# Two-layer hybrid encoder with three attention branches and a gated feed-forward

A Trainium2 kernel in Tile, and a series of changes to it. Each change is traced through the code, then its result is given.

Each of the two layers runs `mixer` and then `ffn`: a norm is transposed, modulated and split into a high and a low F32R part in `hT`, projected block by block, used by three attention branches, gated, summed into `y` and multiplied by `w_out`. A list `plan` fixes the order of the weight loads; `more_loads` issues them on the sync queue, and `pump` splits each `raw` tile of a weight item into pieces that `get` hands to the matmuls. Python generators in `queue`, `active` and `urgent` are advanced by `beat` between matmuls, so attention work is emitted in the gaps of the projections. TensorE accumulates in the PSUM tiles of tags `g` and `x`, while ScalarE and VectorE evacuate them. Slots and semaphores follow from the order in which the code emits reads and writes of each tile.

## The inputs

The reference program's inputs, by name, type and shape:

~~~text
x: float32 [1, 256, 1024]
c: float32 [1, 1024]
positions: int32 [1, 256]
ada_w: float32 [2, 1024, 6144]
ada_b: float32 [2, 6144]
norm1_g: float32 [2, 1024]
w_in: float32 [2, 1024, 6733]
b_in: float32 [2, 6733]
rel_bias: float32 [2, 5, 257]
w_branch: float32 [2, 1024, 1024]
w_out: float32 [2, 1024, 1024]
norm2_g: float32 [2, 1024]
w_ffn_in: float32 [2, 1024, 5632]
w_ffn_out: float32 [2, 2816, 1024]
final_g: float32 [1024]
~~~

## The kernel

This version passes the check below.

~~~python
import math
from contextlib import ExitStack
import numpy as np
import concourse.bass as bass
import concourse.tile as tile
from concourse import mybir
from concourse._compat import with_exitstack
from concourse.masks import make_identity
F32 = mybir.dt.float32
F32R = mybir.dt.float32r
I32 = mybir.dt.int32
AF = mybir.ActivationFunctionType
OP = mybir.AluOpType
PSUM = bass.MemoryType.PSUM
P = 128
D = 1024
S = 256
T = 2
DEPTH = 2
KT = D // P
HD = 64
FFN = 2816
FKT = FFN // P
W_A, W_BC = 384, 320
H_A, H_BC = 6, 5
IN_WIDTH = 6733
EPS = 1e-6
TOPK = 64
ROT, HALF = 16, 8
MASKED = -1e30
NOT_ADMITTED = -3.0e38
TAKEN = -3.3e38
O_QA, O_KA, O_VA, O_QI, O_KI = 0, 384, 768, 1152, 1664
O_B, O_C, O_F, O_G = 1736, 2696, 3656, 3661
def _span(*pairs):
    return np.concatenate([np.arange(o, o + n) for o, n in pairs])
IN_BLOCKS = [
    ("qi", _span((O_QI, 512))),
    ("kwv", _span((O_KI, 72), (O_VA, W_A))),
    ("qa", _span((O_QA, W_A))),
    ("ka", _span((O_KA, W_A))),
    ("fb", _span((O_B, 256), (O_B + W_BC, 256))),
    ("f4", _span((O_B + 256, 64), (O_C + 256, 64), (O_B + W_BC + 256, 64), (O_C + W_BC + 256, 64))),
    ("vb", _span((O_B + 2 * W_BC, W_BC))),
    ("fc", _span((O_C, 256), (O_C + W_BC, 256))),
    ("vf", _span((O_C + 2 * W_BC, 326))),
] + [(f"g{j}", _span((O_G + 512 * j, 512))) for j in range(6)]
BY_FEATURE = [n for n, _ in IN_BLOCKS if n[0] in "fg"]
BCOL, BROW = {}, {}
for _n, _c in IN_BLOCKS:
    if _n in BY_FEATURE:
        BCOL[_n] = sum(len(c) for m, c in IN_BLOCKS if m in BCOL) // P
    else:
        BROW[_n] = sum(len(c) for m, c in IN_BLOCKS if m in BROW)
N_BCOL = sum(len(c) for m, c in IN_BLOCKS if m in BCOL) // P
N_BROW = sum(len(c) for m, c in IN_BLOCKS if m in BROW)
FFN_BLOCKS = [(o, min(512, FFN - o)) for o in range(0, FFN, 512)]
FFN_OUT_UNITS = [(k0, 4, cb) for k0 in range(0, FKT - 6, 4) for cb in range(2)] + [
    (k0, n, cb) for cb in range(2) for k0, n in ((FKT - 6, 4), (FKT - 2, 2))]
ADA_ORDER = ["sc1", "sh1", "g1", "sc2", "sh2", "g2"]
ADA_COL = {"sh1": 0, "sc1": 1, "g1": 2, "sh2": 3, "sc2": 4, "g2": 5}
BRANCH_ROWS = [(0, W_A), (W_A, W_BC), (W_A + W_BC, W_BC)]
def _in_offsets():
    off, out = 0, []
    for _, cols in IN_BLOCKS:
        out.append(off)
        off += D * len(cols)
    return out, off
IN_OFF, IN_SIZE = _in_offsets()
@with_exitstack
def hybrid_encoder(ctx: ExitStack, tc: tile.TileContext, a):
    nc = tc.nc
    RAW_BUFS, SPLIT_BUFS = 4, 6
    const = ctx.enter_context(tc.tile_pool(name="const", bufs=1))
    mods = ctx.enter_context(tc.tile_pool(name="mods", bufs=2))
    rows = ctx.enter_context(tc.tile_pool(name="rows", bufs=1))
    rawp = ctx.enter_context(tc.tile_pool(name="rawp", bufs=RAW_BUFS))
    splitp = ctx.enter_context(tc.tile_pool(name="splitp", bufs=SPLIT_BUFS))
    work = ctx.enter_context(tc.tile_pool(name="work", bufs=2))
    small = ctx.enter_context(tc.tile_pool(name="small", bufs=4))
    psum = ctx.enter_context(tc.tile_pool(name="psum", bufs=1, space=PSUM))
    def ps_gemm(w):
        return psum.tile([P, 512], F32, tag="g", name="ps_g", bufs=4)[:, :w]
    def ps_x():
        return psum.tile([P, 512], F32, tag="x", name="ps_x", bufs=4)
    def flat(src, off, dims):
        return bass.AP(tensor=src.tensor, offset=src.offset + off, ap=dims)
    plan = []
    st_load, st_item, st_piece = [0], [0], [0]
    raws, ready = {}, []
    pieces_out, pieces_done = [0], [0]
    def emit_load(i):
        it = plan[i]
        if it[0] == "w":
            _, src, off, nk, w = it
        else:
            _, l, name, q = it
            src, nk, w = a["ada_w"], 4, 512
            off = ((l * 6 + ADA_ORDER.index(name)) * 4 + q) * P * 2048
        raw = rawp.tile([P, 4 * 512], F32, tag="raw", name="raw")
        nc.sync.dma_start(raw[:, :nk * w], flat(src, off, [[nk * w, P], [1, nk * w]]))
        raws[i] = raw
    raw_free = [0]
    def more_loads():
        while st_load[0] < len(plan) and st_load[0] < raw_free[0] + RAW_BUFS:
            emit_load(st_load[0])
            st_load[0] += 1
    def pump(limit=99):
        more_loads()
        while limit > 0 and st_item[0] < st_load[0] and pieces_out[0] - pieces_done[0] < SPLIT_BUFS:
            i = st_item[0]
            it = plan[i]
            limit -= 1
            if it[0] == "w":
                _, src, off, nk, w = it
                k = st_piece[0]
                n = min(2, nk - k)
                hi = splitp.tile([P, 2 * 512], F32R, tag="whi", name="whi")[:, :n * w]
                lo = splitp.tile([P, 2 * 512], F32R, tag="wlo", name="wlo")[:, :n * w]
                r = raws[i][:, k * w:(k + n) * w]
                nc.scalar.activation(hi, r, AF.Copy)
                nc.vector.tensor_sub(lo, r, hi.bitcast(F32))
                ready.append((hi.rearrange("p (k w) -> p k w", w=w), lo.rearrange("p (k w) -> p k w", w=w), n))
                pieces_out[0] += 1
                st_piece[0] = k + n
                if st_piece[0] < nk:
                    continue
                st_piece[0] = 0
                raw_free[0] += 1
            else:
                spawn(ada_mac(*it[1:], raws[i]))
            del raws[i]
            st_item[0] += 1
            more_loads()
    def get():
        while not ready:
            pump(1)
            if not ready:
                advance(urgent)
        return ready.pop(0)
    def done(n=1, more=True):
        pieces_done[0] += n
        if more:
            pump()
    WINDOW = 3
    clock = [0.0]
    queue, active, urgent = [], [], []
    def advance(gens):
        for e in list(gens):
            if clock[0] >= e[1]:
                try:
                    e[1] = clock[0] + next(e[0])
                except StopIteration:
                    gens.remove(e)
    def beat(ns):
        clock[0] += ns
        advance(urgent)
        while len(active) < WINDOW and queue and not (queue[0] is None and active):
            g = queue.pop(0)
            if g is not None:
                active.append([g, clock[0]])
        advance(active)
    def spawn(g, first=0.0):
        urgent.append([g, clock[0] + first])
    def drain(flag=None):
        while (queue or active or urgent) if flag is None else not flag():
            beat(1000.0)
    posi = const.tile([P, T], I32, name="posi")
    nc.scalar.dma_start(posi, a["posT"])
    cond = const.tile([P, D], F32, name="cond")
    nc.scalar.dma_start(cond, flat(a["c"], 0, [[0, P], [1, D]]))
    x_sb = []
    for t in range(T):
        xt = const.tile([P, D], F32, name=f"x{t}")
        nc.scalar.dma_start(xt, a["x"][t * P:(t + 1) * P, :])
        x_sb.append(xt)
    nc.scalar.activation(cond, cond, AF.Silu)
    ident = const.tile([P, P], F32, name="ident")
    make_identity(nc, ident)
    adab = const.tile([P, DEPTH, 6, KT], F32, name="adab")
    nc.gpsimd.dma_start(adab, a["ada_bT"])
    ngain = const.tile([P, DEPTH, 2, KT], F32, name="ngain")
    nc.gpsimd.dma_start(ngain, a["norm_gT"])
    bcol = const.tile([P, DEPTH, N_BCOL], F32, name="bcol")
    nc.gpsimd.dma_start(bcol, a["b_col"])
    ones = const.tile([P, P], F32, name="ones")
    nc.vector.memset(ones, 1.0)
    neghalf = const.tile([P, 1], F32, name="neghalf")
    nc.vector.memset(neghalf, -0.5)
    tri = const.tile([P, P], F32, name="tri")
    causal = const.tile([P, 384], F32, name="causal")
    halfpi = const.tile([P, 1], F32, name="halfpi")
    cc = const.tile([P, T, ROT], F32, name="cc")
    sn = const.tile([P, T, HALF], F32, name="sn")
    nsn = const.tile([P, T, HALF], F32, name="nsn")
    def more_constants():
        nc.gpsimd.affine_select(out=tri, in_=ones, compare_op=OP.is_ge, fill=0.0, base=0,
                                pattern=[[1, P]], channel_multiplier=-1)
        nc.vector.memset(causal, 0.0)
        for o in (0, 256):
            nc.gpsimd.affine_select(out=causal[:, o:o + P], in_=causal[:, o:o + P], compare_op=OP.is_ge,
                                    fill=-MASKED, base=0, pattern=[[-1, P]], channel_multiplier=1)
    def rope_tables():
        nc.vector.memset(halfpi, math.pi / 2)
        inv = small.tile([P, HALF], F32, name="inv", bufs=1)
        for i in range(HALF):
            f = float(np.float32(500000.0) ** (np.float32(-2 * i) / np.float32(ROT)))
            nc.vector.memset(inv[:, i:i + 1], f)
        posf = small.tile([P, T], F32, name="posf", bufs=1)
        nc.vector.tensor_copy(posf, posi)
        r = small.tile([P, T, HALF], F32, name="ang", bufs=1)
        for t in range(T):
            nc.vector.tensor_scalar(r[:, t], inv, posf[:, t:t + 1], None, op0=OP.mult)
        magic = 12582912.0
        k = small.tile([P, T, HALF], F32, name="kk", bufs=1)
        kh = small.tile([P, T, HALF], F32, name="kh", bufs=1)
        nc.vector.tensor_scalar(k, r, 1.0 / (2 * math.pi), magic, op0=OP.mult, op1=OP.add)
        nc.vector.tensor_scalar(k, k, -magic, None, op0=OP.add)
        nc.vector.tensor_scalar(kh, k, 2.0 ** -11, magic, op0=OP.mult, op1=OP.add)
        nc.vector.tensor_scalar(kh, kh, -magic, 2.0 ** 11, op0=OP.add, op1=OP.mult)
        nc.vector.tensor_sub(k, k, kh)
        rest, e = 2 * math.pi, -9
        for i in range(4):
            part = rest if i == 3 else math.floor(rest / 2.0 ** e) * 2.0 ** e
            rest -= part
            e -= 12
            for kk in (kh, k):
                nc.vector.scalar_tensor_tensor(r, kk, -float(np.float32(part)), r, op0=OP.mult, op1=OP.add)
        nc.vector.tensor_scalar(r, r, -3.1415925, 3.1415925, op0=OP.max, op1=OP.min)
        nc.scalar.activation(sn, r, AF.Sin)
        nc.vector.scalar_tensor_tensor(r, r, -1.0, r, op0=OP.mult, op1=OP.max)
        nc.scalar.activation(cc[:, :, :HALF], r, AF.Sin, bias=halfpi, scale=-1.0)
        nc.vector.tensor_copy(cc[:, :, HALF:], cc[:, :, :HALF])
        nc.vector.tensor_scalar(nsn, sn, -1.0, None, op0=OP.mult)
    def mm3(ps, lh, ll, wh, wl, start, stop):
        nc.tensor.matmul(ps, lh, wh, start=start, stop=False)
        nc.tensor.matmul(ps, lh, wl, start=False, stop=False)
        nc.tensor.matmul(ps, ll, wh, start=False, stop=stop)
    hT = [const.tile([P, T, KT, P], F32R, name=f"hT{i}") for i in range(2)]
    def evac_split(ps, hi, lo):
        nc.scalar.activation(hi, ps, AF.Copy)
        nc.vector.tensor_sub(lo, ps, hi.bitcast(F32))
    mod, q_done = {}, [0]
    def ada_mac(l, name, q, r):
        if q == 0:
            mod[l, name] = mods.tile([P, KT], F32, tag="m" + name, name="m" + name)
        m = mod[l, name][:, 2 * q:2 * q + 2]
        for j in range(2):
            wj = r[:, j * D:(j + 1) * D]
            nc.vector.tensor_tensor_reduce(out=wj, in0=wj, in1=cond, scale=1.0, scalar=0.0, op0=OP.mult,
                                           op1=OP.add, accum_out=m[:, j:j + 1])
            if j == 0:
                yield 0
        raw_free[0] += 1
        more_loads()
        nc.vector.tensor_add(m, m, adab[:, l, ADA_COL[name], 2 * q:2 * q + 2])
        if name[:2] == "sc":
            which = int(name[2]) - 1
            nc.vector.scalar_tensor_tensor(m, m, 1.0, ngain[:, l, which, 2 * q:2 * q + 2],
                                           op0=OP.add, op1=OP.mult)
        if (l, name) == (0, "sh1"):
            q_done[0] = q + 1
        if name[0] == "g" and q % 2:
            yield 3000
            if q == 1:
                mod[l, name + "row"] = rows.tile([P, D], F32, tag="grow", name="grow")
            ps = ps_x()
            for j in range(4):
                k = 2 * q - 2 + j
                nc.tensor.transpose(ps[:, j * P:(j + 1) * P], mod[l, name][:, k:k + 1].to_broadcast([P, P]), ident)
            nc.scalar.copy(mod[l, name + "row"][:, (q - 1) * 256:(q + 1) * 256], ps)
    class Norm:
        def __init__(self, t, l=None, which=None):
            self.t, self.l, self.which = t, l, which
            self.sq = small.tile([P, 2], F32, name="sq")
            self.xn = work.tile([P, D], F32, tag="xn", name="xn")
        def square(self, cb):
            cs = slice(cb * 512, (cb + 1) * 512)
            nc.scalar.activation(self.xn[:, cs], x_sb[self.t][:, cs], AF.Square, accum_out=self.sq[:, cb:cb + 1])
        def rstd(self):
            v = small.tile([P, 1], F32, name="var")
            nc.gpsimd.tensor_tensor(v, self.sq[:, 0:1], self.sq[:, 1:2], op=OP.add)
            nc.gpsimd.tensor_scalar(v, v, 1.0 / D, EPS, op0=OP.mult, op1=OP.add)
            self.rs = small.tile([P, 1], F32, name="rs")
            nc.gpsimd.tensor_tensor(self.rs, v, neghalf, op=OP.pow)
        def scale(self, on_act=False):
            if on_act:
                nc.scalar.activation(self.xn, x_sb[self.t], AF.Copy, scale=self.rs)
            else:
                nc.vector.tensor_scalar(self.xn, x_sb[self.t], self.rs, None, op0=OP.mult)
        def transpose(self, g):
            ps = ps_x()
            for j in range(4):
                kt = g * 4 + j
                nc.tensor.transpose(ps[:, j * P:(j + 1) * P], self.xn[:, kt * P:(kt + 1) * P], ident)
            return ps
        def modulate(self, g, ps, on_act, h=None, part=(0, 4)):
            sc, sh = mod[self.l, f"sc{self.which}"], mod[self.l, f"sh{self.which}"]
            if h is None:
                h = work.tile([P, 512], F32, tag="h32", name="h32")
            for j in range(*part):
                kt = g * 4 + j
                js = slice(j * P, (j + 1) * P)
                if on_act:
                    nc.scalar.activation(h[:, js], ps[:, js], AF.Identity, bias=sh[:, kt:kt + 1],
                                         scale=sc[:, kt:kt + 1])
                else:
                    nc.vector.tensor_scalar(h[:, js], ps[:, js], sc[:, kt:kt + 1], sh[:, kt:kt + 1],
                                            op0=OP.mult, op1=OP.add)
            return h
        def split(self, g, h, part=(0, 4)):
            hi, lo = [v[:, self.t, g * 4 + part[0]:g * 4 + part[1], :].rearrange("p k q -> p (k q)") for v in hT]
            h = h[:, part[0] * P:part[1] * P]
            nc.scalar.activation(hi, h, AF.Copy)
            nc.vector.tensor_sub(lo, h, hi.bitcast(F32))
        def to_hT(self):
            ps = [self.transpose(g) for g in range(2)]
            h = [self.modulate(g, ps[g], g == 0) for g in range(2)]
            for g in range(2):
                self.split(g, h[g])
    def piece_mm(ps, t, kt0, pc, last, act=hT, beats=True):
        wh, wl, n = pc
        for k in range(n):
            kt = kt0 + k
            for tt in ((0, 1) if t is None else (t,)):
                mm3(ps[tt], act[0][:, tt, kt, :], act[1][:, tt, kt, :], wh[:, k], wl[:, k],
                    start=(kt == 0), stop=(kt == last))
            if beats:
                beat((3 if t is not None else 6) * wh.shape[2] * 0.42)
    def block(w):
        ps = [ps_gemm(w) for _ in range(T)]
        for p in range(4):
            piece_mm(ps, None, 2 * p, get(), KT - 1)
            done()
        return ps
    def mm3_T(ps, f, wh, wl, ah, al, start, stop):
        c = slice(f * P, (f + 1) * P)
        first = start and f % 2 == 0
        nc.tensor.matmul(ps, wh[:, c], ah, start=first, stop=False, skip_group_check=True)
        nc.tensor.matmul(ps, wh[:, c], al, start=False, stop=False, skip_group_check=True)
        nc.tensor.matmul(ps, wl[:, c], ah, start=False, stop=stop, skip_group_check=True)
    def block_T(w):
        ps = [ps_gemm(512) for _ in range(w // 256)]
        for p in range(4):
            wh, wl, n = get()
            for f in range(w // P):
                for k in range(n):
                    kt = 2 * p + k
                    mm3_T(ps[f // 2][:, (f % 2) * S:(f % 2 + 1) * S], f, wh[:, k], wl[:, k],
                          hT[0][:, :, kt, :], hT[1][:, :, kt, :], kt == 0, kt == KT - 1)
                beat(6 * 107)
            done()
        return ps
    def residual(l, name, t, cb, ps):
        g = mod[l, name + "row"][:, cb * 512:(cb + 1) * 512]
        xs = x_sb[t][:, cb * 512:(cb + 1) * 512]
        tmp = work.tile([P, 512], F32, tag="h32", name="tmp")
        nc.vector.tensor_mul(tmp, ps, g)
        nc.vector.tensor_add(xs, xs, tmp)
    def closing(l, name, pso, pcs, k0, last, act, norms, first_w):
        def run(t, cb):
            kt = k0
            for pc in pcs[cb]:
                piece_mm({t: pso[t, cb]}, t, kt, pc, last, act)
                kt += pc[2]
        run(0, 0)
        residual(l, name, 0, 0, pso[0, 0])
        norms[0].square(0)
        run(0, 1)
        residual(l, name, 0, 1, pso[0, 1])
        norms[0].square(1)
        norms[0].rstd()
        if first_w is None:
            norms[0].finish()
        else:
            norms[0].scale()
        run(1, 0)
        done(len(pcs[0]), False)
        residual(l, name, 1, 0, pso[1, 0])
        norms[1].square(0)
        if first_w is None:
            run(1, 1)
            residual(l, name, 1, 1, pso[1, 1])
            norms[1].square(1)
            norms[1].rstd()
            norms[1].finish()
            return None
        norms[0].to_hT()
        pump()
        run(1, 1)
        residual(l, name, 1, 1, pso[1, 1])
        norms[1].square(1)
        norms[1].rstd()
        norms[1].scale()
        done(len(pcs[1]), False)
        ps = [ps_gemm(first_w) for _ in range(T)]
        held = []
        for p in range(4):
            held.append(get())
            piece_mm(ps, 0, 2 * p, held[p], KT - 1, beats=False)
            if p == 2:
                norms[1].to_hT()
                pump()
        for p in range(4):
            piece_mm(ps, 1, 2 * p, held[p], KT - 1)
            done()
        return ps
    def mixer(l, ap, first):
        st = {}
        y = [work.tile([P, D], F32, tag="xn", name=f"y{i}") for i in range(2)]
        def bias_row(name, w):
            if name in BY_FEATURE:
                return None
            b = work.tile([P, 512], F32, tag="brow", name="bias")[:, :w]
            nc.gpsimd.dma_start(b, flat(a["b_row"], l * N_BROW + BROW[name], [[0, P], [1, w]]))
            return b
        def rope(view, t):
            H = view.shape[1]
            xr = view[:, :, 0:ROT]
            ta = ap.tile([P, 8, ROT], F32, tag="ra", name="ra")[:, :H]
            tb = ap.tile([P, 8, ROT], F32, tag="rb", name="rb")[:, :H]
            def bc(v):
                return v[:, None, :].to_broadcast([P, H, v.shape[1]])
            nc.gpsimd.tensor_tensor(ta, xr, bc(cc[:, t]), op=OP.mult)
            nc.gpsimd.tensor_tensor(tb[:, :, :HALF], xr[:, :, HALF:], bc(nsn[:, t]), op=OP.mult)
            nc.gpsimd.tensor_tensor(tb[:, :, HALF:], xr[:, :, :HALF], bc(sn[:, t]), op=OP.mult)
            nc.gpsimd.tensor_tensor(xr, ta, tb, op=OP.add)
        def to_pairs(src, width, dst, scale):
            n = -(-width // P)
            for p0 in range(0, n, 2):
                m = min(2, n - p0)
                ps = ps_x()
                for j in range(m):
                    c = (p0 + j) * P
                    w = min(P, width - c)
                    for t in range(T):
                        nc.tensor.transpose(ps[:w, j * S + t * P:j * S + (t + 1) * P], src[t][:, c:c + w], ident)
                full = [j for j in range(m) if (p0 + j + 1) * P <= width]
                if full:
                    f = len(full)
                    nc.scalar.activation(dst[:, p0:p0 + f, :].rearrange("p a b -> p (a b)"), ps[:, :f * S],
                                         AF.Copy, scale=scale)
                if len(full) < m:
                    w = width - (p0 + m - 1) * P
                    nc.scalar.activation(dst[:w, p0 + m - 1, :], ps[:w, (m - 1) * S:m * S], AF.Copy, scale=scale)
                yield 1000
        def biased(ps, w, b):
            out = []
            for t in range(T):
                pr = ap.tile([P, 512], F32, tag="pr", name="pr", bufs=4)
                nc.vector.tensor_add(pr[:, :w], ps[t], b)
                out.append(pr)
            return out
        def heads(v, H):
            return v.rearrange("p (h d) -> p h d", d=HD)
        def evac(name, w, ps, b):
            if name == "qi":
                pr = biased(ps, w, b)
                for t in range(T):
                    rope(heads(pr[t][:, :512], 8), t)
                yield 6000
                st["qi"] = ap.tile([P, 5, S], F32, tag="qiW", name="qiT", bufs=1)[:, :4]
                yield from to_pairs(pr, 512, st["qi"], 1.0)
            elif name == "kwv":
                kk = []
                st["wi"] = ap.tile([P, T, 8], F32, name="wi", bufs=1)
                st["va"] = ap.tile([P, T, W_A], F32, name="va", bufs=1)
                for t in range(T):
                    pr = ap.tile([P, P], F32, tag="k2", name="k2")
                    nc.vector.tensor_add(pr[:, :72], ps[t][:, :72], b[:, :72])
                    nc.vector.tensor_scalar(st["wi"][:, t], pr[:, HD:HD + 8], 8 ** -0.5 * 64 ** -0.5, None,
                                            op0=OP.mult)
                    rope(heads(pr[:, :HD], 1), t)
                    nc.gpsimd.tensor_copy(pr[:, HD:], pr[:, :HD])
                    kk.append(pr)
                for t in range(T):
                    nc.vector.tensor_add(st["va"][:, t], ps[t][:, 72:], b[:, 72:])
                yield 5000
                st["ki"] = ap.tile([P, 1, S], F32, name="kiT", bufs=1)
                yield from to_pairs(kk, P, st["ki"], 1.0)
            elif name in ("qa", "ka"):
                pr = biased(ps, w, b)
                for t in range(T):
                    rope(heads(pr[t][:, :W_A], H_A), t)
                yield 6000
                dst = ap.tile([P, 3, S], F32, name=name[0] + "aT", bufs=1)
                yield from to_pairs(pr, w, dst, 0.125 if name[0] == "q" else 1.0)
                st[name] = dst
            elif name in ("vb", "vf"):
                v = ap.tile([P, T, w], F32, name="v_" + name, bufs=1)
                for t in range(T):
                    nc.vector.tensor_add(v[:, t], ps[t], b)
                st[name] = v
            elif name[0] == "f":
                n = len(ps)
                dst = [ap.tile([P, 3 - n, S] if n == 1 else [P, 2, S], F32, name=f"{name}_{i}", bufs=1) for i in range(n)]
                for f in range(2 * n):
                    q = f < n
                    nc.scalar.activation(dst[f // 2][:, f % 2, :], ps[f // 2][:, (f % 2) * S:(f % 2 + 1) * S],
                                         AF.Identity, bias=bcol[:, l, BCOL[name] + f:BCOL[name] + f + 1],
                                         scale=0.125 if q else 1.0)
                if name == "f4":
                    st["q4"], st["k4"] = dst[0][:, 0], dst[0][:, 1]
                else:
                    st["q" + name[1]], st["k" + name[1]] = dst
            else:
                g = []
                for i in range(2):
                    gt = ap.tile([P, 512], F32, tag="gate", name="gate", bufs=4)
                    for f in range(2):
                        c = BCOL[name] + 2 * i + f
                        nc.scalar.activation(gt[:, f * S:(f + 1) * S], ps[i][:, f * S:(f + 1) * S], AF.Tanh,
                                             bias=bcol[:, l, c:c + 1], scale=0.5)
                    g.append(gt)
                st[name] = g
            return
            yield 0
        def scores(q, k):
            ps = ps_x()
            nc.tensor.matmul(ps[:, 0:P], q[:, 0:P], k[:, 0:P], start=True, stop=True)
            nc.tensor.matmul(ps[:, P:3 * P], q[:, P:S], k, start=True, stop=True)
            return ps
        def operands(br, h):
            r = slice((h % 2) * HD, (h % 2) * HD + HD)
            if br > 0 and h == 4:
                r = slice((br - 1) * HD, br * HD)
                return st["q4"][r], st["k4"][r]
            return st["q" + "abc"[br]][r, h // 2, :], st["k" + "abc"[br]][r, h // 2, :]
        REG = [slice(0, P), slice(P, 3 * P)]
        def idx_head(h):
            if h == 0:
                st["sc"] = ap.tile([P, 384], F32, name="sc", bufs=1)
            sc = st["sc"]
            r = slice((h % 2) * HD, (h % 2) * HD + HD)
            ps = scores(st["qi"][r, h // 2, :], st["ki"][r, 0, :])
            re = ap.tile([P, 384], F32, tag="lg", name="re", bufs=WINDOW)
            nc.scalar.activation(re, ps[:, :384], AF.Relu)
            yield 2000
            for t in range(T):
                w = st["wi"][:, t, h:h + 1]
                if h == 0:
                    nc.vector.tensor_scalar(sc[:, REG[t]], re[:, REG[t]], w, None, op0=OP.mult)
                else:
                    nc.vector.scalar_tensor_tensor(sc[:, REG[t]], re[:, REG[t]], w, sc[:, REG[t]],
                                                   op0=OP.mult, op1=OP.add)
        def topk(t):
            sc = st["sc"]
            if t == 0:
                st["ma"] = sc
                nc.gpsimd.memset(sc[0:HD, HD:P], NOT_ADMITTED)
                nc.gpsimd.memset(sc[0:HD, P + 192:P + 256], NOT_ADMITTED)
                yield 1500
            for i in range(TOPK // 8):
                m8 = small.tile([P, 8], F32, name="m8")
                nc.vector.max(out=m8, in_=sc[:, REG[t]])
                nc.vector.match_replace(out=sc[:, REG[t]], in_to_replace=m8, in_values=sc[:, REG[t]],
                                        imm_value=TAKEN)
                if i % 2:
                    yield 1500
            nc.vector.tensor_scalar(st["ma"][:, REG[t]], sc[:, REG[t]], (NOT_ADMITTED + TAKEN) / 2, MASKED,
                                    op0=OP.is_gt, op1=OP.mult)
        def load_rel():
            st["rel"] = ap.tile([P, H_BC, S], F32, tag="qiW", name="relW", bufs=1)
            nc.gpsimd.dma_start(st["rel"], flat(a["relW"], l * P * H_BC * S, [[H_BC * S, P], [1, H_BC * S]]))
            nc.gpsimd.memset(st["rel"][0:HD, :, 192:256], MASKED)
            yield 0
        def forget():
            f = ap.tile([P, T, H_BC], F32, name="fl", bufs=1)
            nc.vector.tensor_copy(f, st["vf"][:, :, W_BC:W_BC + H_BC])
            ab = ap.tile([P, T, H_BC], F32, name="fa", bufs=1)
            nc.vector.scalar_tensor_tensor(ab, f, -1.0, f, op0=OP.mult, op1=OP.max)
            nc.scalar.activation(ab, ab, AF.Exp, scale=-1.0)
            nc.scalar.activation(ab, ab, AF.Ln, bias=1.0)
            yield 6000
            nc.vector.scalar_tensor_tensor(f, f, 0.0, ab, op0=OP.min, op1=OP.subtract)
            yield 3000
            ps = ps_x()
            nc.tensor.matmul(ps[:, 0:H_BC], tri, f[:, 0], start=True, stop=True)
            nc.tensor.matmul(ps[:, 8:8 + H_BC], ones, f[:, 0], start=True, stop=False)
            nc.tensor.matmul(ps[:, 8:8 + H_BC], tri, f[:, 1], start=False, stop=True)
            F = ap.tile([P, T, H_BC], F32, name="F", bufs=1)
            nc.vector.tensor_copy(F, ps[:, 0:16].rearrange("p (t h) -> p t h", t=T)[:, :, :H_BC])
            st["F"] = F
            yield 3000
        def forget_bias(h, b):
            F = st["F"]
            ps = ps_x()
            for t in range(T):
                nc.tensor.transpose(ps[:, t * P:(t + 1) * P], F[:, t, h:h + 1].to_broadcast([P, P]), ident)
            nc.vector.scalar_tensor_tensor(b[:, REG[0]], ps[:, 0:P], F[:, 0, h:h + 1], causal[:, REG[0]],
                                           op0=OP.subtract, op1=OP.add)
            nc.vector.scalar_tensor_tensor(b[:, REG[1]], ps[:, 0:S], F[:, 1, h:h + 1], causal[:, REG[1]],
                                           op0=OP.subtract, op1=OP.add)
        def head(br, h):
            q, k = operands(br, h)
            v = st[("va", "vb", "vf")[br]]
            if br == 0:
                bias = [st["ma"][:, REG[0]], st["ma"][:, REG[1]]]
            elif br == 1:
                bias = [st["rel"][:, h, P:S], st["rel"][:, h, :]]
            if h == 0:
                st["o", br] = ap.tile([P, T, W_A], F32, tag="o", name="o")
            o = st["o", br]
            lg = ap.tile([P, 384], F32, tag="lg", name="lg", bufs=WINDOW)
            if br == 2:
                forget_bias(h, lg)
                bias = [lg[:, REG[0]], lg[:, REG[1]]]
            ps = scores(q, k)
            mx = small.tile([P, T], F32, name="mx")
            sm = small.tile([P, T], F32, name="sm")
            for t in range(T):
                nc.vector.tensor_tensor_reduce(out=lg[:, REG[t]], in0=ps[:, REG[t]], in1=bias[t], scale=1.0,
                                               scalar=-3.0e38, op0=OP.subtract if br == 2 else OP.add, op1=OP.max,
                                               accum_out=mx[:, t:t + 1])
            nc.vector.tensor_scalar(mx, mx, -1.0, None, op0=OP.mult)
            for t in range(T):
                nc.scalar.activation(lg[:, REG[t]], lg[:, REG[t]], AF.Exp, bias=mx[:, t:t + 1],
                                     accum_out=sm[:, t:t + 1])
            yield 4000
            pt = ps_x()
            for i in range(3):
                nc.tensor.transpose(pt[:, i * P:(i + 1) * P], lg[:, i * P:(i + 1) * P], ident)
            pT = lg
            nc.scalar.activation(pT, pt[:, :384], AF.Copy, scale=0.5)
            nc.vector.reciprocal(sm, sm)
            yield 2500
            vs = slice(h * HD, (h + 1) * HD)
            nc.tensor.matmul(pt[:, 384:448], pT[:, 0:P], v[:, 0, vs], start=True, stop=True)
            nc.tensor.matmul(pt[:, 448:512], pT[:, P:2 * P], v[:, 0, vs], start=True, stop=False)
            nc.tensor.matmul(pt[:, 448:512], pT[:, 2 * P:], v[:, 1, vs], start=False, stop=True)
            nc.vector.tensor_mul(o[:, :, vs], pt[:, 384:512].rearrange("p (t d) -> p t d", t=T),
                                 sm[:, :, None].to_broadcast([P, T, HD]))
        def finish(br):
            yield 2500
            while br > 0 and ("done", br - 1) not in st:
                yield 0
            o = st["o", br]
            width = W_A if br == 0 else W_BC
            oh = ap.tile([P, 3, S], F32R, tag="oh", name="oh", bufs=1)
            ol = ap.tile([P, 3, S], F32R, tag="ol", name="ol", bufs=1)
            for c in range(3):
                w = min(P, width - c * P)
                ps = ps_x()
                for t in range(T):
                    nc.tensor.transpose(ps[:w, t * P:(t + 1) * P], o[:, t, c * P:c * P + w], ident)
                evac_split(ps[:w, :S], oh[:w, c], ol[:w, c])
                yield 500
            st["oT", br] = (oh, ol)
        def split_y(cb, i):
            f0 = cb * 4 + 2 * i
            yv = y[cb][:, i * 512:(i + 1) * 512].rearrange("p (f t q) -> p t f q", f=2, t=T)
            hi, lo = [v[:, :, f0:f0 + 2, :] for v in hT]
            nc.scalar.activation(hi, yv, AF.Copy)
            nc.vector.tensor_sub(lo, yv, hi.bitcast(F32))
        def branch(br, cb):
            oh, ol = st["oT", br]
            width = W_A if br == 0 else W_BC
            g = st[f"g{br * 2 + cb}"]
            ps = [ps_gemm(512) for _ in range(2)]
            pcs = [get(), get()]
            for f in range(4):
                for c in range(3):
                    wh, wl, _ = pcs[c // 2]
                    w = min(P, width - c * P)
                    mm3_T(ps[f // 2][:, (f % 2) * S:(f % 2 + 1) * S], f, wh[:w, c % 2], wl[:w, c % 2],
                          oh[:w, c], ol[:w, c], c == 0, c == 2)
                if f % 2:
                    i = f // 2
                    yi = y[cb][:, i * 512:(i + 1) * 512]
                    if br == 0:
                        nc.vector.scalar_tensor_tensor(yi, g[i], 1.0, ps[i], op0=OP.add, op1=OP.mult)
                    else:
                        nc.vector.scalar_tensor_tensor(g[i], g[i], 1.0, ps[i], op0=OP.add, op1=OP.mult)
                        nc.vector.tensor_add(yi, yi, g[i])
                    if (br, cb) == (2, 1):
                        split_y(1, i)
                beat(9 * 107)
            done(2)
        at = {
            "kwv": [None] + [(idx_head, h) for h in range(8)] + [None, (topk, 0), (topk, 1)],
            "ka": [None, (load_rel,)] + [(head, 0, h) for h in range(6)] + [None, (finish, 0)],
            "vb": [None] + [(head, 1, h) for h in range(5)] + [None, (finish, 1)],
            "vf": [None, (forget,), None] + [(head, 2, h) for h in range(5)] + [None, (finish, 2)],
        }
        bias = {0: bias_row(IN_BLOCKS[0][0], len(IN_BLOCKS[0][1]))}
        def later(f, args):
            if f is finish:
                spawn(finish(*args))
                return
            yield from f(*args)
        for i, (name, cols) in enumerate(IN_BLOCKS):
            w = len(cols)
            if name == "g5":
                drain(lambda: ("oT", 2) in st and "g4" in st)
                branch(2, 0)
            if i + 1 < len(IN_BLOCKS):
                bias[i + 1] = bias_row(IN_BLOCKS[i + 1][0], len(IN_BLOCKS[i + 1][1]))
            if first:
                ps = first.pop(0)
            else:
                ps = block_T(w) if name in BY_FEATURE else block(w)
            e = evac(name, w, ps, bias.pop(i))
            d = next(e, None)
            if d is not None:
                spawn(e, d)
            if name == "g5":
                for j in range(2):
                    split_y(0, j)
            if name in at:
                queue.append(wait_for([u[0] for u in urgent]))
                queue.extend(None if q is None else later(q[0], q[1:]) for q in at[name])
            if name in ("g1", "g3"):
                br = int(name[1]) // 2
                drain(lambda: ("oT", br) in st and f"g{br * 2 + 1}" in st)
                branch(br, 0)
                branch(br, 1)
                st["done", br] = True
        drain(lambda: "g5" in st)
        branch(2, 1)
        drain()
        pso = {}
        pcs = {0: [], 1: []}
        for kg in range(2):
            for cb in range(2):
                for p in range(2):
                    pc = get()
                    if kg == 1:
                        pcs[cb].append(pc)
                        continue
                    if p == 0:
                        pso[0, cb], pso[1, cb] = ps_gemm(512), ps_gemm(512)
                    piece_mm({t: pso[t, cb] for t in range(T)}, None, 2 * p, pc, KT - 1)
                    done()
        drain()
        norms = [Norm(t, l, 2) for t in range(T)]
        return closing(l, "g1", pso, pcs, 4, KT - 1, hT, norms, FFN_BLOCKS[0][1])
    def wait_for(gens):
        while any(g is u[0] for g in gens for u in urgent):
            yield 0
    def ffn(l, fp, first, next_w, norms_of):
        aT = [fp.tile([P, FKT, S], F32R, name=f"aT{i}", bufs=1) for i in range(2)]
        aV = [v.rearrange("p k (t q) -> p t k q", t=T) for v in aT]
        def act(k0, n, sg):
            yield 4000
            for t in range(T):
                pt = ps_x()
                for j in range(n):
                    nc.tensor.transpose(pt[:, j * P:(j + 1) * P], sg[t][:, j * P:(j + 1) * P], ident)
                evac_split(pt[:, :n * P].rearrange("p (k q) -> p k q", q=P), aV[0][:, t, k0:k0 + n],
                           aV[1][:, t, k0:k0 + n])
                yield 1000
        def silu(ps):
            out = []
            for p in ps:
                g = fp.tile([P, 512], F32, tag="sg", name="sg", bufs=4)
                nc.scalar.activation(g, p, AF.Silu)
                out.append(g)
            return out
        for c0, w in FFN_BLOCKS:
            k0 = c0 // P
            if first:
                sg = silu(first.pop(0))
                psu = block(w)
                for t in range(T):
                    nc.vector.tensor_mul(sg[t], sg[t], psu[t])
                e = act(k0, w // P, sg)
                spawn(e, next(e))
                continue
            sg = silu(block_T(w))
            psu = block_T(w)
            for i, g in enumerate(sg):
                nc.vector.tensor_mul(g, g, psu[i])
                hi, lo = [v[:, k0 + 2 * i:k0 + 2 * i + 2, :].rearrange("p k q -> p (k q)") for v in aT]
                nc.scalar.activation(hi, g, AF.Copy)
                nc.vector.tensor_sub(lo, g, hi.bitcast(F32))
        pso = {}
        pcs = {0: [], 1: []}
        for k0, nk, cb in FFN_OUT_UNITS:
            for p in range(0, nk, 2):
                pc = get()
                if k0 >= FKT - 6:
                    pcs[cb].append(pc)
                    continue
                if k0 == 0 and p == 0:
                    pso[0, cb], pso[1, cb] = ps_gemm(512), ps_gemm(512)
                piece_mm({t: pso[t, cb] for t in range(T)}, None, k0 + p, pc, FKT - 1, aV)
                done()
        drain()
        return closing(l, "g2", pso, pcs, FKT - 6, FKT - 1, aV, norms_of(), next_w)
    def ada_items(l, names):
        return [("ada", l, n, q) for n in names for q in range(4)]
    def mix(ws, adas, skip):
        out, n = [], len(ws)
        todo = list(adas)
        for i, w in enumerate(ws):
            out.append(w)
            want = len(adas) * (i + 1 - skip) // max(1, n - 2 * skip)
            while todo and len(adas) - len(todo) < want:
                out.append(todo.pop(0))
        return out + todo
    def in_unit(l, i, kg):
        w = len(IN_BLOCKS[i][1])
        return ("w", a["w_in"], l * IN_SIZE + IN_OFF[i] + kg * P * 4 * w, 4, w)
    def mixer_units(l):
        ws = []
        for i, (name, _) in enumerate(IN_BLOCKS):
            ws += [in_unit(l, i, kg) for kg in range(2)]
            brs = {"g1": [(0, 0), (0, 1)], "g3": [(1, 0), (1, 1)], "g4": [(2, 0)], "g5": [(2, 1)]}.get(name, [])
            ws += [("w", a["w_branch"], ((l * 3 + br) * 2 + cb) * P * 1536, 3, 512) for br, cb in brs]
        ws += [("w", a["w_out"], (l * 4 + cb * 2 + kg) * P * 2048, 4, 512) for kg in range(2) for cb in range(2)]
        return ws
    def ffn_units(l):
        ws, off = [], l * 2 * D * FFN
        for _, w in FFN_BLOCKS:
            for _ in range(2):
                ws += [("w", a["w_ffn_in"], off + kg * P * 4 * w, 4, w) for kg in range(2)]
                off += D * w
        off = l * FFN * D
        for k0, nk, cb in FFN_OUT_UNITS:
            ws.append(("w", a["w_ffn_out"], off + k0 * P * D + cb * nk * P * 512, nk, 512))
        return ws
    ws = mixer_units(0)
    ada = [[("ada", 0, n, q) for n in ("sc1", "sh1")] for q in range(4)]
    plan += ada[0] + [ws[0]] + ada[1] + [ws[2]] + ada[2] + [ws[1]] + ada[3] + [ws[3]]
    plan += mix(ws[4:], ada_items(0, ["g1", "sc2", "sh2"]), 4)
    plan += mix(ffn_units(0), ada_items(0, ["g2"]) + ada_items(1, ["sc1", "sh1"]), 4)
    plan += mix(mixer_units(1), ada_items(1, ["g1", "sc2", "sh2"]), 4)
    plan += mix(ffn_units(1), ada_items(1, ["g2"]), 4)
    class Final(Norm):
        def finish(self):
            for cb in range(2):
                cs = slice(cb * 512, (cb + 1) * 512)
                nc.vector.scalar_tensor_tensor(self.xn[:, cs], x_sb[self.t][:, cs], self.rs, gain[:, cs],
                                               op0=OP.mult, op1=OP.mult)
                nc.sync.dma_start(a["out"][self.t * P:(self.t + 1) * P, cs], self.xn[:, cs])
        def scale(self):
            pass
    nc.vector.tensor_scalar(bcol[:, :, BCOL["g0"]:], bcol[:, :, BCOL["g0"]:], 0.5, None, op0=OP.mult)
    for f in ("fb", "fc"):
        nc.vector.tensor_scalar(bcol[:, :, BCOL[f]:BCOL[f] + 2], bcol[:, :, BCOL[f]:BCOL[f] + 2], 0.125, None,
                                op0=OP.mult)
    nc.vector.tensor_scalar(bcol[:, :, BCOL["f4"]:BCOL["f4"] + 1], bcol[:, :, BCOL["f4"]:BCOL["f4"] + 1], 0.125,
                            None, op0=OP.mult)
    rope_tables()
    norms = [Norm(t, 0, 1) for t in range(T)]
    xps = {}
    for t in range(T):
        for cb in range(2):
            norms[t].square(cb)
        norms[t].rstd()
        norms[t].scale(on_act=True)
        for g in range(2):
            xps[t, g] = norms[t].transpose(g)
    more_constants()
    first = [[ps_gemm(len(IN_BLOCKS[i][1])) for _ in range(T)] for i in range(2)]
    hs, held = {}, [[], []]
    for q in range(4):
        g, two = q // 2, ((q % 2) * 2, (q % 2) * 2 + 2)
        while (0, f"sh1") not in mod or q_done[0] <= q:
            pump(1)
            advance(urgent)
        for t in range(T):
            if q % 2 == 0:
                hs[t] = None
            hs[t] = norms[t].modulate(g, xps[t, g], t == 0, hs[t], two)
        for t in range(T):
            norms[t].split(g, hs[t], two)
        if q % 2 == 0:
            for i in range(2):
                held[i] = [get(), get()]
        for i in range(2):
            piece_mm(first[i], None, 2 * q, held[i][q % 2], KT - 1, beats=q == 3)
        if q % 2:
            done(4, q == 3)
    for l in range(DEPTH):
        with tc.tile_pool(name=f"mix{l}", bufs=2) as ap:
            ps = mixer(l, ap, first)
        first = [ps]
        last = l + 1 == DEPTH
        with tc.tile_pool(name=f"ffn{l}", bufs=2) as fp:
            if last:
                gain = fp.tile([P, D], F32, name="gain", bufs=1)
                nc.gpsimd.dma_start(gain, flat(a["final_g"], 0, [[0, P], [1, D]]))
                ffn(l, fp, first, None, lambda: [Final(t) for t in range(T)])
            else:
                ps = ffn(l, fp, first, len(IN_BLOCKS[0][1]), lambda: [Norm(t, l + 1, 1) for t in range(T)])
                first = [ps]
def _blocks(w, cols):
    out = []
    for c0, n in cols:
        b = w[:, c0:c0 + n].reshape(-1, P, n)
        for k0 in range(0, b.shape[0], 4):
            out.append(b[k0:k0 + 4].transpose(1, 0, 2).ravel())
    return np.concatenate(out)
def _layout(i):
    i = {k: np.asarray(v) for k, v in i.items()}
    a = {}
    a["x"] = np.ascontiguousarray(i["x"].reshape(S, D))
    a["c"] = np.ascontiguousarray(i["c"].reshape(D))
    a["posT"] = np.ascontiguousarray(i["positions"].reshape(T, P).T.astype(np.int32))
    halves = [(0, 512), (512, 512)]
    a["ada_w"] = np.concatenate([
        i["ada_w"][l][:, ADA_COL[n] * D:(ADA_COL[n] + 1) * D].reshape(D, 4, 2, P).transpose(1, 3, 2, 0).ravel()
        for l in range(DEPTH) for n in ADA_ORDER])
    ab = i["ada_b"].reshape(DEPTH, 6, KT, P)
    a["ada_bT"] = np.ascontiguousarray(ab.transpose(3, 0, 1, 2))
    ng = np.stack([i["norm1_g"], i["norm2_g"]], axis=1).reshape(DEPTH, 2, KT, P)
    a["norm_gT"] = np.ascontiguousarray(ng.transpose(3, 0, 1, 2))
    a["w_in"] = np.concatenate([np.concatenate([_blocks(i["w_in"][l][:, c], [(0, len(c))]) for _, c in IN_BLOCKS]) for l in range(DEPTH)])
    a["b_row"] = np.concatenate([i["b_in"][l][c] for l in range(DEPTH) for n, c in IN_BLOCKS if n in BROW])
    bc = np.concatenate([i["b_in"][:, c] for n, c in IN_BLOCKS if n in BCOL], axis=1)
    a["b_col"] = np.ascontiguousarray(bc.reshape(DEPTH, N_BCOL, P).transpose(2, 0, 1))
    where = np.clip(P + np.arange(P)[:, None] - np.arange(S)[None, :], -P, P) + P
    a["relW"] = np.ascontiguousarray(i["rel_bias"][:, :, where].transpose(0, 2, 1, 3)).ravel()
    br = []
    for l in range(DEPTH):
        for r0, n in BRANCH_ROWS:
            w = i["w_branch"][l, r0:r0 + n]
            if n < W_A:
                w = np.concatenate([w, np.zeros((W_A - n, D), w.dtype)])
            br.append(_blocks(w, halves))
    a["w_branch"] = np.concatenate(br)
    a["w_out"] = np.concatenate([_blocks(i["w_out"][l], halves) for l in range(DEPTH)])
    a["w_ffn_in"] = np.concatenate([
        _blocks(i["w_ffn_in"][l], [(o + h * FFN, w) for o, w in FFN_BLOCKS for h in range(2)])
        for l in range(DEPTH)])
    fo = []
    for l in range(DEPTH):
        for k0 in range(0, FFN, 512):
            fo.append(_blocks(i["w_ffn_out"][l, k0:k0 + 512], halves))
    a["w_ffn_out"] = np.concatenate(fo)
    a["final_g"] = np.ascontiguousarray(i["final_g"])
    return a
def kernel(**inputs):
    import concourse.bacc as bacc
    from concourse.bass_utils import run_bass_kernel_spmd
    arrays = _layout(inputs)
    nc = bacc.Bacc("TRN2", target_bir_lowering=False, num_devices=1)
    aps = {k: nc.dram_tensor(f"in_{k}_dram", v.shape, mybir.dt.from_np(v.dtype), kind="ExternalInput").ap()
           for k, v in arrays.items()}
    aps["out"] = nc.dram_tensor("out_0_dram", (S, D), F32, kind="ExternalOutput").ap()
    with tile.TileContext(nc) as tc:
        hybrid_encoder(tc, aps)
    r = run_bass_kernel_spmd(nc, [{f"in_{k}_dram": v for k, v in arrays.items()}], core_ids=[0])
    return r.results[0]["out_0_dram"].reshape(1, S, D)
~~~

## The check

Each version is built for the chip and then run in the instruction-level simulator with its race detector on. The run must end, and the outputs must be finite and agree with the reference within bounds. A version can fail by a data race (a PSUM bank conflict among them), a semaphore race, a deadlock, NaN or inf, wrong values, a read of memory that it has not written, or a refusal by the build. The simulator fills memory that was never written with NaN and refuses most reads of bytes that still belong to an earlier tile. Tile gives a tile its slot at its first write; tiles of one tag take their slots in the order in which the code first writes them, while other ready work may be reordered; a deadlock over slots is found when the kernel is built.

## Change 1, to the kernel above

~~~diff
--- before.py
+++ after.py
@@ -646,12 +646,6 @@
                 evac_split(ps[:w, :S], oh[:w, c], ol[:w, c])
                 yield 500
             st["oT", br] = (oh, ol)
-        def split_y(cb, i):
-            f0 = cb * 4 + 2 * i
-            yv = y[cb][:, i * 512:(i + 1) * 512].rearrange("p (f t q) -> p t f q", f=2, t=T)
-            hi, lo = [v[:, :, f0:f0 + 2, :] for v in hT]
-            nc.scalar.activation(hi, yv, AF.Copy)
-            nc.vector.tensor_sub(lo, yv, hi.bitcast(F32))
         def branch(br, cb):
             oh, ol = st["oT", br]
             width = W_A if br == 0 else W_BC
@@ -672,8 +666,12 @@
                     else:
                         nc.vector.scalar_tensor_tensor(g[i], g[i], 1.0, ps[i], op0=OP.add, op1=OP.mult)
                         nc.vector.tensor_add(yi, yi, g[i])
-                    if (br, cb) == (2, 1):
-                        split_y(1, i)
+                    if br == 2:
+                        f0 = cb * 4 + 2 * i
+                        yv = yi.rearrange("p (f t q) -> p f t q", f=2, t=T)
+                        hi, lo = [v[:, :, f0:f0 + 2, :].rearrange("p t f q -> p f t q") for v in hT]
+                        nc.scalar.activation(hi, yv, AF.Copy)
+                        nc.vector.tensor_sub(lo, yv, hi.bitcast(F32))
                 beat(9 * 107)
             done(2)
         at = {
@@ -703,9 +701,6 @@
             d = next(e, None)
             if d is not None:
                 spawn(e, d)
-            if name == "g5":
-                for j in range(2):
-                    split_y(0, j)
             if name in at:
                 queue.append(wait_for([u[0] for u in urgent]))
                 queue.extend(None if q is None else later(q[0], q[1:]) for q in at[name])
~~~

The change inlines `split_y` into `branch`, so that for `br == 2` both column halves of `y` are split into `hT` right after they are summed, and drops the separate calls after block `g5`. Two things are to be checked: whether every read of `hT` by `block_T` for `g5` precedes these writes, and whether the rearranged `hi`, `lo` and `yv` views pair the same elements as before.

In the iteration for `g5` the loop runs `branch(2, 0)` first and only then `ps = block_T(w) if name in BY_FEATURE else block(w)`. With `br == 2` and `cb == 0`, `f0` is 0 for `i = 0` and 2 for `i = 1`, so the new lines write `hT` slices 0 to 3. The `block_T` that follows reads `hT[0][:, :, kt, :]` and `hT[1][:, :, kt, :]` for `kt` 0 to 7. Those reads are emitted after the writes and depend on them. Four of the eight contraction slices of `g5` therefore hold the split of `y[0]` in place of the modulated norm.

`mm3_T` puts feature tile `f`, token tile `t`, token `q` of a half at column `f * 256 + t * 128 + q`. `yv` is indexed in that order, and `rearrange("p t f q -> p f t q")` gives `hi` and `lo` the same order, so the pairing is right.

The wrong sums pass through `AF.Tanh` into `st["g5"]`. `branch(2, 1)` scales its product by them, so `y[1]` is wrong in both layers, and so is the output.

Verdict: it gives wrong values.

Result: the version gave wrong values.

~~~text
output 0 (1, 256, 1024): relative error 4.991e-01 (under 2e-2 is asked for); farthest at (0, 115, 889): 3.254533052444458 for -2.58849835395813
~~~

## Change 2, to the kernel above

~~~diff
--- before.py
+++ after.py
@@ -599,7 +599,7 @@
             elif br == 1:
                 bias = [st["rel"][:, h, P:S], st["rel"][:, h, :]]
             if h == 0:
-                st["o", br] = ap.tile([P, T, W_A], F32, tag="o", name="o")
+                st["o", br] = ap.tile([P, T, W_A], F32, tag="o", name="o",bufs=3)
             o = st["o", br]
             lg = ap.tile([P, 384], F32, tag="lg", name="lg", bufs=WINDOW)
             if br == 2:
~~~

The change requests three buffers instead of the pool's default two for the tiles of tag `o` in `head`. Two things are to be checked: whether the `mix` pool with one more `[P, T, W_A]` slot still fits in SBUF beside the other pools, and whether each `finish` reads only columns of `st["o", br]` that the heads of its own branch have written.

Per partition, the pools that live for the whole kernel take about 133.5 KiB: `const` 32.1, `rawp` 4 × 8 = 32, `splitp` 2 × 6 × 4 = 48, `work` 16, and `rows`, `mods` and `small` 5.4. With two `o` slots the `mix` pool takes about 67.3 KiB. One slot is 2 × 384 × 4 = 3072 bytes, so the third brings the sum to about 203.8 KiB. The Trainium skill's page "SBUF — State Buffer" gives about 208 KiB usable, so the pool fits. The `ffn` pool opens after the `mix` block has closed.

Head `h` writes `o[:, :, vs]`, columns `h * HD` to `h * HD + 63` of both token tiles. Six heads of branch 0 fill 384 columns; five heads of branches 1 and 2 fill 320. `finish` takes `w = min(P, width - c * P)`: 128, 128, 128 for `W_A` and 128, 128, 64 for `W_BC`, which are exactly those columns. The `None` in front of `(finish, br)` is popped only when `active` is empty, so every head has emitted its writes. The key `("o", br)` keeps each branch on its own tile.

Verdict: it passes the check.

Result: the version passed the check.

## Change 3, to the kernel above

~~~diff
--- before.py
+++ after.py
@@ -703,9 +703,6 @@
             d = next(e, None)
             if d is not None:
                 spawn(e, d)
-            if name == "g5":
-                for j in range(2):
-                    split_y(0, j)
             if name in at:
                 queue.append(wait_for([u[0] for u in urgent]))
                 queue.extend(None if q is None else later(q[0], q[1:]) for q in at[name])
~~~

The change removes the loop that calls `split_y(0, j)` for both halves after block `g5` has been evacuated. Two things are to be checked: whether `hT` slices 0 to 3 hold the split of `y[0]` when the `w_out` products read them, and whether the `split_y(1, i)` calls in `branch` write `hT` only after the last read by `block_T` for `g5`.

All eight `hT` slices receive the modulated norm from `split`, and the projection blocks read it from there. The remaining call, `split_y(1, i)`, has `f0 = cb * 4 + 2 * i`, that is 4 and 6, so it overwrites slices 4 to 7 with `y[1]`. The latest writes of slices 0 to 3 are still those of the norm. The `w_out` loop with `kg == 0` calls `piece_mm` with `2 * p` for `p` 0 and 1 and the default `act=hT`, so it reads `kt` 0 to 3. The first 512 rows of `w_out` are therefore multiplied by the normalised input, and `y[0]` never enters the sum. `closing` starts at `k0` 4 and adds the `y[1]` half correctly.

`branch(2, 1)` stands after the block loop and after `drain(lambda: "g5" in st)`. `st["g5"]` is made from the sums of that `block_T`, whose reads of `hT` are all emitted earlier, so the writes of slices 4 to 7 are ordered behind them. This place holds.

`residual` adds the mixed sum to `x_sb` in both layers, so the output values are wrong.

Verdict: it gives wrong values.

Result: the version gave wrong values.

~~~text
output 0 (1, 256, 1024): relative error 1.023e+00 (under 2e-2 is asked for); farthest at (0, 43, 573): -5.7820892333984375 for 3.742478847503662
~~~

## Change 4, to the kernel above

~~~diff
--- before.py
+++ after.py
@@ -70,7 +70,7 @@
 @with_exitstack
 def hybrid_encoder(ctx: ExitStack, tc: tile.TileContext, a):
     nc = tc.nc
-    RAW_BUFS, SPLIT_BUFS = 4, 6
+    RAW_BUFS, SPLIT_BUFS = 3, 6
     const = ctx.enter_context(tc.tile_pool(name="const", bufs=1))
     mods = ctx.enter_context(tc.tile_pool(name="mods", bufs=2))
     rows = ctx.enter_context(tc.tile_pool(name="rows", bufs=1))
~~~

The change lowers `RAW_BUFS` from 4 to 3, which shrinks the `rawp` pool and the number of loads that `more_loads` may run ahead of `raw_free`. Two things are to be checked: whether each load that `more_loads` emits takes a `raw` slot whose earlier readers have all been emitted, and whether `get` and the start-up loop on `q_done` always make progress with three loads.

`more_loads` emits a load only while `st_load[0] < raw_free[0] + RAW_BUFS`, and the pool has the same `RAW_BUFS` slots. `raw_free[0]` grows by one for a weight item after the `hi` and `lo` instructions of its last piece, and for an `ada` item after both `tensor_tensor_reduce` calls, which are its last uses of `r`. At each load at most two earlier `raw` tiles still have readers to be emitted, in whatever order items end. One of the three slots thus belongs to a tile whose readers are all emitted, or is unused.

When `get` finds `ready` empty and every loaded item taken, three `ada_mac` generators hold the slots. Each was spawned at the current `clock[0]` and reaches its `raw_free[0] += 1` past a single `yield 0`, so two calls of `advance(urgent)` free it without time passing. The start-up loop calls `pump(1)` and `advance(urgent)` in turn. In `plan`, one weight unit of two pieces stands between one `sh1` quarter and the next, and `done(4, q == 3)` follows every second quarter, so the limit of six pieces never keeps `pump` from `sh1` quarter `q`, and `q_done[0]` passes `q` each time. Both loops end. `mix` puts its last four weight units behind all its `ada` items, and `drain()` runs before `closing`, so the later modulation values are also emitted before they are read.

Verdict: it passes the check.

Result: the version passed the check.
